# A change to a kernel

A Trainium2 kernel in Tile. Each change is traced through the code before it is run; then its result is given, and at the end why.

## The inputs

From the reference program:

~~~python
D_MODEL = 1024
BATCH = 1
SEQ = 256
DEPTH = 1
D_MIX = D_MODEL
ATT_WIDTH = D_MIX // 2
POOL_WIDTH = D_MIX - ATT_WIDTH
HEAD_DIM = 64
N_HEADS = ATT_WIDTH // HEAD_DIM
IDX_HEADS = 4
IDX_DIM = 64
IDX_ROPE_DIM = 32
INDEX_TOPK = 256
POOL_WINDOWS = (2, 4, 8, 16)
N_POOL_GROUPS = len(POOL_WINDOWS)
POOL_CH = POOL_WIDTH // N_POOL_GROUPS
D_FF = 2816
ROPE_THETA = 10000.0
NORM_EPS = 1e-6
Q_BLOCK = 128
IN_SPLITS = (ATT_WIDTH, ATT_WIDTH, ATT_WIDTH, IDX_HEADS * IDX_DIM, IDX_DIM, IDX_HEADS, POOL_WIDTH)
IN_COLS = sum(IN_SPLITS)
CHUNK = 128
A_WIDTH = D_MODEL
A_HEADS = 8
A_HEAD_DIM = A_WIDTH // A_HEADS
B_WIDTH = D_MODEL
B_GROUPS = 16
B_GROUP_DIM = B_WIDTH // B_GROUPS
CONV_WIDTH = 3
D_FF_2 = ((8 * D_MODEL // 3 + 127) // 128) * 128
N_IN = 2 * A_WIDTH + 3 * B_WIDTH + 2 * D_MODEL
EPS = 1e-6
_drawn_inputs = setup_inputs
def setup_inputs(seed=0):
    out = dict(first_inputs(seed))
    for name, value in second_inputs(seed + 1).items():
        if name != "x":
            out[name + "_2"] = value
    return out
def setup_inputs(seed=0):
    import zlib
    import numpy as np
    out = dict(_drawn_inputs(seed))
    spreads = {}
    factors = {'ffn1_norm': 2.995,
     'q_norm': 8.0,
     'k_norm': 8.0,
     'ffn2_norm': 6.077,
     'sgu_norm_2': 36.528,
     'sgu_b_2': 33.128,
     'ffn2_norm_2': 29.32,
     'pool_scale': 3.932,
     'ffn1_norm_2': 8.0,
     'mix_norm_2': 4.77}
    for name, (base, spread) in spreads.items():
        noise = np.random.default_rng([zlib.crc32(name.encode()), seed]).standard_normal(out[name].shape)
        drawn = base * np.exp(spread * noise) if base else spread * noise
        out[name] = __import__('jax').numpy.asarray(drawn.astype(out[name].dtype))
    for name, factor in factors.items():
        out[name] = (out[name] * factor).astype(out[name].dtype)
    return out
~~~

## The kernel

This version passes the check below.

~~~python
from contextlib import ExitStack, contextmanager
import numpy as np
import concourse.bacc as bacc
import concourse.bass as bass
import concourse.tile as tile
from concourse import mybir
from concourse.bass_utils import run_bass_kernel_spmd
F32 = mybir.dt.float32
F32R = mybir.dt.float32r
AF = mybir.ActivationFunctionType
ALU = mybir.AluOpType
AX = mybir.AxisListType
PSUM = bass.MemoryType.PSUM
P = 128
T = 256
D = 1024
KD = D // P
FF = 2816
KF = FF // P
HD = 64
NH = 8
EPS = 1e-6
NORMS = ("ffn1_norm", "mix_norm", "ffn2_norm", "ffn1_norm_2", "mix_norm_2", "ffn2_norm_2", "final_norm_2")
WINDOWS = (2, 4, 8, 16)
TOPK = 64
NEG = -3.0e38
TAKEN = -3.3e38
TAKEN_EDGE = -3.2e38
MASKED = -1.0e30
WARM = 14
ORDER = "eeaa2a2aa2a2a44bb4b4bbdbdbdddddddddd"
class Block:
    def __init__(self, ctx, tc, a, out):
        self.tc, self.nc, self.a, self.out = tc, tc.nc, a, out
        pool = lambda name, bufs, **k: ctx.enter_context(tc.tile_pool(name=name, bufs=bufs, **k))
        self.const = pool("const", 1)
        self.raw = pool("raw", 2)
        self.wsp = pool("wsp", 3)
        self.big = pool("big", 1)
        self.work = pool("work", 2)
        self.small = pool("small", 4)
        self.psum = pool("psum", 1, space=PSUM)
        self.banks = 0
        self.turn = self.spare = False
        self.late = []
    def bank(self, tag, shape=(P, 512)):
        return self.psum.tile(list(shape), F32, tag=tag, name=tag, bufs={"acc": 5, "tmp": 3}[tag])
    def side(self, shape):
        return self.ps(shape) if self.spare else self.bank("tmp", shape)
    def ps(self, shape=(P, 512)):
        self.banks += 1
        return self.bank("acc" if self.banks % 8 < 5 else "tmp", shape)
    def weights(self, src):
        self.turn = not self.turn and self.spare
        raw = self.block() if self.turn else self.raw.tile([P, 2048], F32, tag="raw", name="raw")
        raw = raw[:, : src.shape[1]]
        self.nc.sync.dma_start(raw, src)
        return self.parts(raw)
    def parts(self, raw):
        hi = self.wsp.tile([P, 2048], F32R, tag="whi", name="whi")[:, : raw.shape[1]]
        lo = self.wsp.tile([P, 2048], F32R, tag="wlo", name="wlo")[:, : raw.shape[1]]
        self.split(hi, lo, raw)
        return hi, lo
    def split(self, hi, lo, x):
        self.nc.scalar.activation(hi, x, AF.Copy)
        self.nc.vector.tensor_tensor(lo, x, hi.bitcast(F32), op=ALU.subtract)
    def mm3(self, ps, a, b, start, stop):
        mm = self.nc.tensor.matmul
        mm(ps, lhsT=a[0], rhs=b[0], start=start, stop=False)
        mm(ps, lhsT=a[0], rhs=b[1], start=False, stop=False)
        mm(ps, lhsT=a[1], rhs=b[0], start=False, stop=stop)
    def both(self, x):
        return x[:, 0, :], x[:, 1, :]
    def mm(self, ps, a, b, start=True, stop=True):
        self.nc.tensor.matmul(ps, lhsT=a, rhs=b, start=start, stop=stop)
    def rsqrt(self, out, in_, scale):
        n = in_.shape[1]
        v = self.small.tile([P, 32], F32, tag="var", name="var")[:, :n]
        self.nc.vector.tensor_scalar(v, in_, scale, EPS, op0=ALU.mult, op1=ALU.add)
        self.nc.gpsimd.tensor_tensor(out, v, self.mhalf[:, :n], op=ALU.pow)
    @contextmanager
    def stage(self, blocks, spare=False):
        with self.tc.tile_pool(name="blocks", bufs=blocks) as self.blocks:
            self.spare = spare
            yield
            self.turn = self.spare = False
    def flush(self, passed=99):
        late, self.late = self.late, []
        for n, f in late:
            if n > passed:
                self.late.append((n - passed, f))
            else:
                f()
    def later(self, f, n=1):
        self.late.append((n, f))
    def rows(self, accs, w, x, k0, nk, last, n=512, tiles=(0, 1)):
        for t in tiles:
            for k in range(k0, k0 + nk):
                s = slice((k - k0) * n, (k - k0) * n + n)
                self.mm3(accs[t][:, :n], self.both(x[:, k, :, t * P : t * P + P]), (w[0][:, s], w[1][:, s]), k == 0, k == last)
    def token_major(self, accs, src, n, c):
        self.rows(accs, self.weights(src[c]), self.hT, 4 * c, 4, KD - 1, n)
    def combined(self, dst, x):
        tt = self.nc.vector.tensor_tensor
        whole = self.block().rearrange("p (k t) -> p k t", t=T)
        tt(whole, x[:, :, 0, :].bitcast(F32), x[:, :, 1, :].bitcast(F32), op=ALU.add)
        (x11, x21), (x12, x22) = [[whole[:, 4 * c : 4 * c + 4, t * P : t * P + P] for t in range(2)] for c in range(2)]
        s = self.block().rearrange("p (k t) -> p k t", t=P)
        s1, s2, s3, s4 = [s[:, 4 * i : 4 * i + 4, :] for i in range(4)]
        tt(s1, x21, x22, op=ALU.subtract)
        tt(s2, x11, s1, op=ALU.subtract)
        tt(s3, x21, x11, op=ALU.subtract)
        tt(s4, x12, s2, op=ALU.subtract)
        yield
        self.split(dst[:, :, 0, :], dst[:, :, 1, :], s)
    def block(self, src=None):
        b = self.blocks.tile([P, 2048], F32, tag="block", name="block")
        if src is not None:
            self.nc.gpsimd.dma_start(b, src)
        return b
    def quad(self, pool, b, x, xc):
        nc, tt = self.nc, self.nc.vector.tensor_tensor
        of_x = lambda c, t: lambda k: self.both(x[:, 4 * c + k, :, t * P : t * P + P])
        of_xc = lambda i: lambda k: self.both(xc[:, 4 * i + k, :, :])
        def product(left, w):
            ps = self.bank("tmp")
            for k in range(4):
                c = slice(k * 512, k * 512 + 512)
                self.mm3(ps, left(k), (w[0][:, c], w[1][:, c]), k == 0, k == 3)
            return ps
        p = lambda tag: pool.tile([P, 512], F32, tag=tag, name=tag)
        def copy(ps, tag):
            y = p(tag)
            nc.scalar.activation(y, ps, AF.Copy)
            return y
        more = lambda w, src: nc.gpsimd.dma_start(w, src, accum_op=ALU.add)
        (b11, b12), (b21, b22) = b
        w12 = self.block(b12)
        more(w12, b22)
        w11, w22, w21 = self.block(b11), self.block(b22), self.block(b21)
        y11 = copy(product(of_x(0, 0), self.parts(w11)), "p1")
        more(w11, b12)
        yield
        p7 = copy(product(of_xc(2), self.parts(w12)), "p7")
        yield
        y12 = copy(product(of_xc(3), self.parts(w22)), "p3")
        yield
        y21 = p("p2")
        tt(y21, product(of_x(1, 0), self.parts(w21)), y11, op=ALU.add)
        y11, v = y21, y11
        yield
        p5 = copy(product(of_xc(0), self.parts(w11)), "p5")
        yield
        tt(w11, w11, w22, op=ALU.add)
        tt(v, product(of_xc(1), self.parts(w11)), v, op=ALU.subtract)
        yield
        tt(w11, w11, w21, op=ALU.add)
        w = self.parts(w11)
        ps = product(of_x(1, 1), w)
        tt(p7, p7, v, op=ALU.add)
        tt(v, v, p5, op=ALU.add)
        tt(p5, p7, p5, op=ALU.add)
        tt(p7, ps, p7, op=ALU.subtract)
        return y11, p7, y12, v, p5
    def turned(self, dst, x, k):
        for t in range(2):
            n = x[t].shape[1] // P
            pt = self.side((P, 4, P))
            for i in range(n):
                self.nc.tensor.transpose(pt[:, i, :], x[t][:, i * P : i * P + P], self.ident)
            s = slice(t * P, t * P + P)
            self.split(dst[:, k : k + n, 0, s], dst[:, k : k + n, 1, s], pt[:, :n, :])
    def gain(self, norm, k):
        return self.gains[:, NORMS.index(norm) * KD + k :][:, :1]
    def feed(self, k, x, norm):
        g = self.gain(norm, k)
        hi, lo = self.both(self.hT[:, k, :, :])
        self.nc.scalar.activation(hi, x, AF.Copy, scale=g)
        self.nc.vector.scalar_tensor_tensor(lo, x, g, hi.bitcast(F32), op0=ALU.mult, op1=ALU.subtract)
    def squares(self, t, f):
        if f == 0:
            self.sq = self.small.tile([P, 2, 2], F32, tag="sq", name="sq") if t == 0 else self.sq
        junk = self.work.tile([P, 512], F32, tag="junk", name="junk", bufs=1)
        self.nc.scalar.activation(junk, self.X[t][:, f * 512 : f * 512 + 512], AF.Square, accum_out=self.sq[:, f, t : t + 1])
    def rstd(self):
        tot = self.small.tile([P, 2], F32, tag="tot", name="tot")
        self.nc.vector.tensor_tensor(tot, self.sq[:, 0, :], self.sq[:, 1, :], op=ALU.add)
        r = self.small.tile([P, 2], F32, tag="rstd", name="rstd")
        self.rsqrt(r, tot, 1.0 / D)
        return r
    def row(self, r):
        pr = self.ps()
        for t in range(2):
            dg = self.m2.tile([P, P], F32, tag="dg", name="dg", bufs=2)
            self.nc.vector.tensor_scalar(dg, self.ident, r[:, t : t + 1], None, op0=ALU.mult)
            self.mm(pr[:, t * P : t * P + P], self.ones, dg)
        R = self.m2.tile([P, T], F32, tag="R", name="R", bufs=2)
        self.nc.scalar.activation(R, pr[:, :T], AF.Copy)
        return R
    def add(self, accs, f, scale, following, tiles=(0, 1)):
        nc = self.nc
        s = slice(f * 512, f * 512 + 512)
        for t in tiles:
            x = self.X[t][:, s]
            nc.vector.scalar_tensor_tensor(x, accs[t], scale, x, op0=ALU.mult, op1=ALU.add)
        if following is None:
            return
        for t in tiles:
            self.squares(t, f)
        if following == "final_norm_2":
            return
        if f == 0:
            self.hT = self.big.tile([P, KD, 2, T], F32R, tag="hT", name="hT")
        def pair(k):
            pt = self.side((P, 2, T))
            for i in range(2):
                for t in range(2):
                    nc.tensor.transpose(pt[:, i, t * P : t * P + P], self.X[t][:, (k + i) * P : (k + i) * P + P], self.ident)
            for i in range(2):
                self.feed(k + i, pt[:, i, :], following)
        for k in (4 * f, 4 * f + 2):
            self.later(lambda k=k: pair(k), 3)
    def warm_up(self):
        ps = self.bank("tmp")
        for _ in range(WARM):
            self.mm(ps[:, :P], self.ones, self.ones)
    def cold_start(self, accs, src):
        nc, a = self.nc, self.a
        self.hT = self.big.tile([P, KD, 2, T], F32R, tag="hT", name="hT")
        for c in range(2):
            w = []
            for i in range(2):
                raw = self.block()
                hi = self.wsp.tile([P, 2048], F32R, tag="whi", name="whi")
                lo = self.wsp.tile([P, 2048], F32R, tag="wlo", name="wlo")
                w.append((raw, hi, lo))
            for i, k in [(i, k) for k in range(4) for i in range(2)] if c == 0 else [(i, k) for i in range(2) for k in range(4)]:
                kd, s = 4 * c + k, slice(k * 512, k * 512 + 512)
                raw, hi, lo = w[i]
                if i == 0 and k % 2 == 0:
                    xT = self.work.tile([P, 2, T], F32, tag="pr", name="xT", bufs=4)
                    nc.sync.dma_start(xT, a["xT"][:, kd : kd + 2, :])
                (nc.scalar if kd + i == 0 else nc.sync).dma_start(raw[:, s], src[i, c][:, s])
                if kd + i == 0:
                    first = self.small.tile([P, 1], F32, tag="tot1", name="first")
                    nc.scalar.activation(first, self.ones[:, :1], AF.Silu)
                if i == 0:
                    self.feed(kd, xT[:, k % 2, :], "ffn1_norm")
                self.split(hi[:, s], lo[:, s], raw[:, s])
                for t in range(2):
                    self.mm3(accs[i][t], self.both(self.hT[:, kd, :, t * P : t * P + P]), (hi[:, s], lo[:, s]), kd == 0, kd == KD - 1)
                if c == 1 and i == 0 and k == 3:
                    nc.sync.dma_start(self.ident, a["ident"])
                    for t in range(2):
                        nc.sync.dma_start(self.X[t], a["x"][t])
        for t in range(2):
            for f in range(2):
                self.squares(t, f)
    def ffn(self, n, following, first=False):
        nc, a = self.nc, self.a
        gu, d, d_end = a[f"gu{n}"], a[f"d{n}"], a[f"de{n}"]
        with self.stage(4), self.tc.tile_pool(name="act", bufs=1) as pool:
            act = pool.tile([P, KF, 2, T], F32R, tag="act", name="act")
            xc = pool.tile([P, 16, 2, P], F32R, tag="xc", name="xc")
            r = None
            def silu(gs):
                sgs = []
                for t in range(2):
                    sg = self.work.tile([P, 512], F32, tag="sg", name="sg")[:, : gs[t].shape[1]]
                    nc.scalar.activation(sg, gs[t], AF.Silu, scale=r[:, t : t + 1])
                    sgs.append(sg)
                return sgs
            def gated(j, sgs, us):
                prs = []
                for t in range(2):
                    pr = self.work.tile([P, 512], F32, tag="pr", name="pr", bufs=4)[:, : us[t].shape[1]]
                    nc.vector.scalar_tensor_tensor(pr, us[t], r[:, t : t + 1], sgs[t], op0=ALU.mult, op1=ALU.mult)
                    prs.append(pr)
                self.later(lambda: self.turned(act, prs, 4 * j), 4)
            two = lambda: [self.bank("acc") for _ in range(2)]
            def eight(j):
                G = two()
                self.token_major(G, gu[2 * j], 512, 0)
                yield
                self.token_major(G, gu[2 * j], 512, 1)
                sgs = silu([x[:, :T] for x in G] if j == 5 else G)
                if j < 5:
                    yield
                    U = two()
                    self.token_major(U, gu[2 * j + 1], 512, 0)
                    yield
                    self.token_major(U, gu[2 * j + 1], 512, 1)
                gated(j, sgs, [x[:, T:] for x in G] if j == 5 else U)
            def seven(j):
                y11, y21, y12, x, y22 = yield from self.quad(pool, [[gu[2 * j + i, c] for i in range(2)] for c in range(2)], self.hT, xc)
                def rest():
                    tt = nc.vector.tensor_tensor
                    tt(y12, y12, x, op=ALU.add)
                    gated(j, silu([y11, y21]), [y12, y22])
                self.later(rest, 3)
            def down():
                for f in range(2):
                    accs = two()
                    w = lambda c: self.weights(d[f, c] if c < 5 else d_end[f])
                    rows = lambda c, w, last, **k: self.rows(accs, w, act, 4 * c, 4 if c < 5 else 2, last, **k)
                    split = f == 1 and following == "final_norm_2"
                    order = (0, 1, 2, 4, 5, 3) if f == 0 else range(4 if split else 6)
                    for c in order:
                        if f or c:
                            yield
                        rows(c, w(c), 15 if f == 0 else KF - 1)
                    if split:
                        ws = [w(4), w(5)]
                        for t in range(2):
                            for c in (4, 5):
                                rows(c, ws[c - 4], KF - 1, tiles=[t])
                            self.add(accs, f, 0.5, following, [t])
                    else:
                        self.add(accs, f, 0.5, following)
            G, U = two(), two()
            if first:
                self.cold_start((G, U), gu)
            else:
                self.token_major(G, gu[0], 512, 0)
                self.flush()
                self.token_major(U, gu[1], 512, 0)
                self.flush()
                self.token_major(G, gu[0], 512, 1)
            r = self.rstd()
            if not first:
                self.token_major(U, gu[1], 512, 1)
            gated(0, silu(G), U)
            combined = self.combined(xc, self.hT)
            next(combined)
            steps = {"a": seven(1), "b": seven(3), "2": eight(2), "4": eight(4), "e": eight(5), "d": down()}
            for step in ORDER:
                next(steps[step], None)
                self.flush(1 if step in "ab" else 2)
                next(combined, None)
    def rope(self, dst, src, C, S, heads, half):
        nc = self.nc
        t1 = self.m1.tile([P, heads, 2 * half], F32, tag="rope1", name="rope1", bufs=2)
        nc.vector.tensor_tensor(t1, src, C[:, None, :].to_broadcast([P, heads, 2 * half]), op=ALU.mult)
        t2 = self.m1.tile([P, heads, 2 * half], F32, tag="rope2", name="rope2", bufs=2)
        for i in range(2):
            o, s = slice(i * half, i * half + half), slice(half - i * half, 2 * half - i * half)
            nc.vector.tensor_tensor(t2[:, :, o], src[:, :, s], S[:, None, o].to_broadcast([P, heads, half]), op=ALU.mult)
        nc.vector.tensor_tensor(dst, t1, t2, op=ALU.add)
    def mixer1_tables(self):
        nc, a, c1 = self.nc, self.a, self.c1
        load = lambda name, shape, engine=None: self.load(c1, name, shape, engine)
        self.cosi, self.sini = load("cosi", [P, 2, 32]), load("sini", [P, 2, 32])
        cosq, sinq = load("cosq", [P, 2, 64]), load("sinq", [P, 2, 64])
        self.causal, self.ncausal = load("causal", [P, 2, T], nc.gpsimd), load("ncausal", [P, 2, T], nc.gpsimd)
        self.band, self.pw = load("band", [P, 4, 384], nc.gpsimd), load("pool_w", [P, 4, P], nc.gpsimd)
        self.pscale = load("pool_scale", [P, 4], nc.gpsimd)
        self.tabs = {}
        for n in ("q", "k"):
            g = c1.tile([P, HD], F32, tag=f"{n}g", name=f"{n}g")
            nc.sync.dma_start(g, a[f"{n}_norm"].to_broadcast([P, HD]))
            C = c1.tile([P, 2, HD], F32, tag=f"{n}C", name=f"{n}C")
            S = c1.tile([P, 2, HD], F32, tag=f"{n}S", name=f"{n}S")
            nc.vector.tensor_tensor(C, cosq, g[:, None, :].to_broadcast([P, 2, HD]), op=ALU.mult)
            for i in range(2):
                o, s = slice(i * 32, i * 32 + 32), slice(32 - i * 32, 64 - i * 32)
                nc.vector.tensor_tensor(S[:, :, o], sinq[:, :, o], g[:, None, s].to_broadcast([P, 2, 32]), op=ALU.mult)
            self.tabs[n] = (C, S)
    def mixer1(self, following):
        nc, a = self.nc, self.a
        NI = 324
        order = [0, 2, 4, 6, 1, 3, 5, 7]
        accs = {}
        def products(name, c, n=512):
            if c == 0:
                accs[name] = [self.ps() for _ in range(2)]
            self.token_major(accs[name], a[f"w_{name}"], n, c)
        products("idx", 0, NI)
        self.flush()
        products("q", 0)
        products("idx", 1, NI)
        rt = self.rstd()
        self.mixer1_tables()
        rr = self.small.tile([P, 2], F32, tag="rr", name="rr")
        nc.vector.tensor_tensor(rr, rt, rt, op=ALU.mult)
        nc.vector.tensor_scalar(rr, rr, 1.0 / HD, None, op0=ALU.mult)
        qiT, wi = [], []
        kiT = self.m1.tile([P, T], F32, tag="kiT", name="kiT")
        for t in range(2):
            r, pi = rt[:, t : t + 1], accs["idx"][t]
            R = self.m1.tile([P, NH, HD], F32, tag="ro", name="R", bufs=2)
            nc.scalar.activation(R[:, 0:5, :], pi[:, 0:320].rearrange("p (h d) -> p h d", d=HD), AF.Copy, scale=r)
            w = self.m1.tile([P, 4], F32, tag="wi", name="wi", bufs=2)
            nc.vector.tensor_scalar(w, pi[:, 320:324], r, 0.5 * HD ** -0.5, op0=ALU.mult, op1=ALU.mult)
            wi.append(w)
            self.rope(R[:, 0:5, 0:32], R[:, 0:5, 0:32], self.cosi[:, t, :], self.sini[:, t, :], 5, 16)
            nc.vector.tensor_copy(R[:, 5, :], R[:, 4, :])
            pt = self.ps((P, 3, P))
            for i in range(3):
                nc.tensor.transpose(pt[:, i, :], R[:, 2 * i : 2 * i + 2, :].rearrange("p h d -> p (h d)"), self.ident)
            qT = self.m1.tile([P, 2, P], F32, tag="qiT", name="qiT", bufs=2)
            nc.scalar.activation(qT, pt[:, 0:2, :], AF.Copy)
            nc.scalar.activation(kiT[:, t * P : t * P + P], pt[:, 2, :], AF.Copy)
            qiT.append(qT)
        products("q", 1)
        left = []
        for t in range(2):
            n = P * (t + 1)
            acc = self.m1.tile([P, T], F32, tag="score", name="score", bufs=2)[:, :n]
            for h in range(4):
                s = slice((h % 2) * HD, (h % 2) * HD + HD)
                pr = self.ps()
                self.mm(pr[:, :n], qiT[t][s, h // 2, :], kiT[s, :n])
                rel = self.m1.tile([P, T], F32, tag="rel", name="rel", bufs=2)[:, :n]
                nc.scalar.activation(rel, pr[:, :n], AF.Relu)
                if h == 0:
                    nc.scalar.activation(acc, rel, AF.Copy, scale=wi[t][:, 0:1])
                else:
                    nc.vector.scalar_tensor_tensor(acc, rel, wi[t][:, h : h + 1], acc, op0=ALU.mult, op1=ALU.add)
            nc.vector.tensor_tensor(acc, acc, self.causal[:, t, :n], op=ALU.min)
            left.append(acc)
        def take(t, rounds):
            for _ in range(rounds):
                m8 = self.small.tile([P, 8], F32, tag="m8", name="m8")
                nc.vector.max(m8, left[t])
                new = self.m1.tile([P, T], F32, tag=f"left{t}", name="left", bufs=2)[:, : left[t].shape[1]]
                nc.vector.match_replace(new, m8, left[t], TAKEN)
                left[t] = new
        rounds = TOPK // 8
        take(0, rounds)
        products("k", 0)
        take(1, rounds // 2)
        def heads(n):
            rs, ros = [], []
            for t in range(2):
                src = accs[n][t].rearrange("p (h d) -> p h d", d=HD)
                ss = self.small.tile([P, NH], F32, tag="ss8", name="ss8")
                for h in range(NH):
                    sq = self.m1.tile([P, HD], F32, tag="sqh", name="sqh", bufs=2)
                    nc.scalar.activation(sq, src[:, h, :], AF.Square, accum_out=ss[:, h : h + 1])
                r = self.small.tile([P, NH], F32, tag=f"r8{n}", name="r8")
                self.rsqrt(r, ss, rr[:, t : t + 1])
                ro = self.m1.tile([P, NH, HD], F32, tag="ro", name="ro", bufs=2)
                self.rope(ro, src, self.tabs[n][0][:, t, :], self.tabs[n][1][:, t, :], NH, 32)
                nc.vector.tensor_scalar(r, r, rt[:, t : t + 1], HD ** -0.5 if n == "q" else 1.0, op0=ALU.mult, op1=ALU.mult)
                if n == "k":
                    for h in range(NH):
                        nc.scalar.activation(ro[:, h, :], ro[:, h, :], AF.Copy, scale=r[:, h : h + 1])
                rs.append(r)
                ros.append(ro)
            return rs, ros
        qk = self.m1.tile([P, 2, 4, T], F32, tag="qk", name="qk")
        def turn(n, ros):
            dT = qk[:, n == "k", :, :]
            for t in range(2):
                pt = self.ps((P, 4, P))
                for i in range(4):
                    nc.tensor.transpose(pt[:, i, :], ros[t][:, 2 * i : 2 * i + 2, :].rearrange("p h d -> p (h d)"), self.ident)
                nc.scalar.activation(dT[:, :, t * P : t * P + P], pt, AF.Copy)
            return dT
        rq, ros = heads("q")
        products("k", 1)
        take(1, rounds - rounds // 2)
        bias = []
        for t in range(2):
            n = P * (t + 1)
            b = self.m1.tile([P, T], F32, tag="bias", name="bias", bufs=2)[:, :n]
            nc.vector.scalar_tensor_tensor(b, left[t], TAKEN_EDGE, self.ncausal[:, t, :n], op0=ALU.is_gt, op1=ALU.max)
            nc.vector.tensor_scalar(b, b, MASKED, None, op0=ALU.mult)
            bias.append(b)
        qT = turn("q", ros)
        def values(n):
            v = self.m1.tile([P, 2, 512], F32, tag=f"{n}s", name=f"{n}s")
            for t in range(2):
                if n == "v":
                    nc.scalar.activation(v[:, t, :], accs[n][t], AF.Copy, scale=rt[:, t : t + 1])
                else:
                    nc.vector.tensor_scalar(v[:, t, :], accs[n][t], rt[:, t : t + 1], None, op0=ALU.mult)
            return v
        _, ros = heads("k")
        products("v", 0)
        products("v", 1)
        kT = turn("k", ros)
        V = values("v")
        products("u", 0)
        Es, sums = [], []
        for t in range(2):
            n = P * (t + 1)
            per = 512 // n
            L = self.m1.tile([P, NH, n], F32, tag=f"L{t}", name="L")
            mx = self.small.tile([P, NH], F32, tag="mx", name="mx")
            for h0 in range(0, NH, per):
                pl = self.ps((P, per, n))
                for i in range(per):
                    h = order[h0 + i]
                    s = slice((h % 2) * HD, (h % 2) * HD + HD)
                    self.mm(pl[:, i, :], qT[s, h // 2, t * P : t * P + P], kT[s, h // 2, :n])
                for i in range(per):
                    nc.vector.tensor_tensor_reduce(L[:, h0 + i, :], pl[:, i, :], bias[t], 1.0, NEG, ALU.add, ALU.max, mx[:, h0 + i : h0 + i + 1])
            for i in range(2):
                m = mx[:, 4 * i : 4 * i + 4]
                nc.vector.scalar_tensor_tensor(m, m, -1.0, rq[t][:, i::2], op0=ALU.mult, op1=ALU.mult)
            sm = self.small.tile([P, NH], F32, tag="sm", name="sm")
            for h in range(NH):
                nc.scalar.activation(L[:, h, :], L[:, h, :], AF.Exp, bias=mx[:, h : h + 1],
                                     scale=rq[t][:, order[h] : order[h] + 1], accum_out=sm[:, h : h + 1])
            Es.append(L)
            sums.append(sm)
        products("u", 1)
        U = values("u")
        mT = [None, self.m1.tile([P, 4, 2, T], F32R, tag="qk", name="mT")]
        def means():
            pls = []
            for i in range(2):
                pp = self.ps((P, 2, T))
                for j in range(2):
                    g = 2 * i + j
                    c = slice(g * P, g * P + P)
                    self.mm(pp[:, j, :], U[:, 0, c], self.band[:, g, 0:T], True, False)
                    self.mm(pp[:, j, P:T], U[:, 1, c], self.band[:, g, T : T + P], False, True)
                pl = self.m1.tile([P, 2, T], F32, tag="pl", name="pl", bufs=2)
                nc.scalar.activation(pl, pp, AF.Copy)
                pls.append(pl)
            return pls
        def pooled(pls):
            for g in range(4):
                p2 = self.ps()
                self.mm(p2[:, :T], self.pw[:, g, :], pls[g // 2][:, g % 2, :])
                hi, lo = self.both(mT[1][:, g, :, :])
                scale = self.pscale[:, g : g + 1]
                nc.scalar.activation(hi, p2[:, :T], AF.Copy, scale=scale)
                nc.vector.scalar_tensor_tensor(lo, p2[:, :T], scale, hi.bitcast(F32), op0=ALU.mult, op1=ALU.subtract)
        def project(half, f):
            accs = [self.ps() for _ in range(2)]
            w = self.weights(a["w_out"][2 * half + f])
            for t in range(2):
                self.rows(accs, w, mT[half], 0, 4, 3, tiles=[t])
                self.flush()
            self.add(accs, f, 1.0, None if half else following)
        ETs = self.big.tile([P, 3 * NH, P], F32, tag="hT", name="ETs")
        def turned(t):
            E = Es[t]
            ET = ETs[:, 8 * t : 16 + 8 * t, :]
            blocks = [(h, b) for h in range(NH) for b in range(t + 1)]
            for i0 in range(0, len(blocks), 4):
                pt = self.ps((P, 4, P))
                for i in range(4):
                    h, b = blocks[i0 + i]
                    nc.tensor.transpose(pt[:, i, :], E[:, h, b * P : b * P + P], self.ident)
                if i0 % 8:
                    nc.vector.tensor_copy(ET[:, i0 : i0 + 4, :], pt)
                else:
                    nc.scalar.activation(ET[:, i0 : i0 + 4, :], pt, AF.Copy)
            return ET
        def attend(t, ET):
            rc = self.small.tile([P, 4, 2], F32, tag="rc", name="rc")
            nc.vector.reciprocal(rc.rearrange("p i j -> p j i"), sums[t].rearrange("p (j i) -> p j i", i=4))
            rc = rc.rearrange("p i j -> p (i j)")
            po = self.ps((P, NH, HD))
            for h in range(NH):
                hd = order[h]
                for b in range(t + 1):
                    self.mm(po[:, hd, :], ET[:, h * (t + 1) + b, :], V[:, b, hd * HD : hd * HD + HD], b == 0, b == t)
            O = self.m1.tile([P, NH, HD], F32, tag="ro", name="O", bufs=2)
            nc.vector.tensor_tensor(O, po, rc[:, :, None].to_broadcast([P, NH, HD]), op=ALU.mult)
            return O
        def out(t, O):
            pt = self.ps((P, 4, P))
            for i in range(4):
                nc.tensor.transpose(pt[:, i, :], O[:, 2 * i : 2 * i + 2, :].rearrange("p h d -> p (h d)"), self.ident)
            s = slice(t * P, t * P + P)
            self.split(mT[0][:, :, 0, s], mT[0][:, :, 1, s], pt)
        ET = turned(0)
        pls = means()
        O = attend(0, ET)
        pooled(pls)
        ET = turned(1)
        mT[0] = self.m1.tile([P, 4, 2, T], F32R, tag="L1", name="mT")
        project(1, 0)
        out(0, O)
        O = attend(1, ET)
        project(1, 1)
        out(1, O)
        project(0, 0)
        project(0, 1)
    def mixer2_tables(self):
        load = lambda name, shape: self.load(self.c2, name, shape, self.nc.gpsimd)
        self.sw, self.sb, self.cw = load("sgu_w", [P, 8, P]), load("sgu_b", [P, 8]), load("conv_w", [P, 8, 3])
        self.sn = self.c2.tile([P, D], F32, tag="sn", name="sn")
        self.nc.gpsimd.dma_start(self.sn, self.a["sgu_norm"].to_broadcast([P, D]))
    def mixer2(self, following):
        nc, a, m2 = self.nc, self.a, self.m2
        def halves(name, f, accs, x, flush=False):
            for c in range(2):
                self.rows(accs, self.weights(a[name][f, c]), x, 4 * c, 4, KD - 1)
                if flush and c == 0:
                    self.flush()
        gv = m2.tile([P, 2, D], F32, tag="gv", name="gv")
        pv = [[self.ps() for _ in range(2)] for _ in range(2)]
        for f in range(2):
            self.rows(pv[f], self.weights(a["w_v2"][f, 0]), self.hT, 0, 4, KD - 1)
            self.flush()
        for f in range(2):
            self.rows(pv[f], self.weights(a["w_v2"][f, 1]), self.hT, 4, 4, KD - 1)
            if f == 0:
                rt = self.rstd()
                self.mixer2_tables()
                sw, sn, cw, sb = self.sw, self.sn, self.cw, self.sb
            for t in range(2):
                nc.scalar.activation(gv[:, t, f * 512 : f * 512 + 512], pv[f][t], AF.Gelu_apprx_tanh, scale=rt[:, t : t + 1])
        for t in range(2):
            ss = self.small.tile([P, 2], F32, tag="ss", name="ss")
            for f in range(2):
                junk = self.work.tile([P, 512], F32, tag="junk", name="junk", bufs=1)
                nc.scalar.activation(junk, gv[:, t, f * 512 : f * 512 + 512], AF.Square, accum_out=ss[:, f : f + 1])
            tot = self.small.tile([P, 1], F32, tag="tot1", name="tot")
            nc.vector.tensor_tensor(tot, ss[:, 0:1], ss[:, 1:2], op=ALU.add)
            r = self.small.tile([P, 1], F32, tag="r1", name="r1")
            self.rsqrt(r, tot, 1.0 / D)
            nc.vector.scalar_tensor_tensor(gv[:, t, :], gv[:, t, :], r, sn, op0=ALU.mult, op1=ALU.mult)
        R = self.row(rt)
        R2 = m2.tile([P, T], F32, tag="R2", name="R2")
        nc.vector.tensor_tensor(R2, R, R, op=ALU.mult)
        def scaled(ps, by):
            x = self.m2.tile([P, T], F32, tag="gn", name="gn", bufs=2)
            nc.vector.tensor_tensor(x, ps[:, :T], by, op=ALU.mult)
            return x
        def column(w, i):
            ps = self.ps()
            for k in range(KD):
                s = slice(i * D + k * P, i * D + k * P + P)
                self.mm3(ps[:, :T], (w[0][:, s], w[1][:, s]), self.both(self.hT[:, k, :, :]), k == 0, k == KD - 1)
            return ps
        yb = m2.tile([P, KD, 2, T], F32R, tag="yb", name="yb")
        for j in range(KD):
            w = self.weights(a["w_cx"][j])
            if j % 2 == 0:
                wb = self.weights(a["w_b2"][j // 2])
            gc = scaled(column(w, 0), R2)
            px = column(w, 1)
            tt = m2.tile([P, T + 2], F32, tag="tt", name="tt", bufs=2)
            nc.gpsimd.memset(tt[:, 0 : T + 2 : T + 1], 0.0)
            nc.vector.tensor_tensor(tt[:, 1 : T + 1], px[:, :T], gc, op=ALU.mult)
            cv = m2.tile([P, T], F32, tag="cv", name="cv", bufs=2)
            nc.vector.tensor_scalar(cv, tt[:, 0:T], cw[:, j, 0:1], None, op0=ALU.mult)
            for i in (1, 2):
                nc.vector.scalar_tensor_tensor(cv, tt[:, i : i + T], cw[:, j, i : i + 1], cv, op0=ALU.mult, op1=ALU.add)
            pb = column(wb, j % 2)
            z = m2.tile([P, T], F32, tag="zb", name="z", bufs=2)
            nc.vector.tensor_tensor(z, scaled(pb, R), cv, op=ALU.mult)
            self.split(yb[:, j, 0, :], yb[:, j, 1, :], z)
        ya = m2.tile([P, KD, 2, T], F32R, tag="ya", name="ya")
        def spatial(f):
            pu = [self.ps() for _ in range(2)]
            halves("w_u2", f, pu, self.hT, flush=True)
            zs = []
            for t in range(2):
                u = self.work.tile([P, 512], F32, tag="sg", name="u")
                nc.scalar.activation(u, pu[t], AF.Gelu_apprx_tanh, scale=rt[:, t : t + 1])
                pg = self.ps((P, 4, P))
                for i in range(4):
                    self.mm(pg[:, i, :], sw[:, 4 * f + i, :], gv[:, t, (4 * f + i) * P : (4 * f + i) * P + P])
                z = self.work.tile([P, 512], F32, tag="pr", name="z", bufs=4)
                for i in range(4):
                    s = slice(i * P, i * P + P)
                    nc.vector.scalar_tensor_tensor(z[:, s], pg[:, i, :], sb[:, 4 * f + i : 4 * f + i + 1], u[:, s], op0=ALU.add, op1=ALU.mult)
                zs.append(z)
            self.later(lambda: self.turned(ya, zs, 4 * f))
        spatial(0)
        spatial(1)
        mT = [m2.tile([P, 4, 2, T], F32R, tag=tag, name="mT") for tag in ("gv", "mT")]
        for f in range(2):
            parts = []
            for name, proj, y in (("w_gb2", "w_pb2", yb), ("w_ga2", "w_pa2", ya)):
                pg = [self.ps() for _ in range(2)]
                halves(name, f, pg, self.hT, flush=True)
                ss = []
                for t in range(2):
                    s = m2.tile([P, 512], F32, tag="s", name="s", bufs=3)
                    nc.scalar.activation(s, pg[t], AF.Sigmoid, scale=rt[:, t : t + 1])
                    ss.append(s)
                py = [self.ps() for _ in range(2)]
                halves(proj, f, py, y)
                for t in range(2):
                    m = self.work.tile([P, 512], F32, tag="pr", name="m", bufs=4)
                    nc.vector.tensor_tensor(m, py[t], ss[t], op=ALU.mult)
                    parts.append(m)
            for t in range(2):
                nc.vector.tensor_tensor(parts[t], parts[t], parts[2 + t], op=ALU.add)
            self.later(lambda parts=parts, f=f: self.turned(mT[f], parts[:2], 0))
        accs = [[self.ps() for _ in range(2)] for _ in range(2)]
        for f in range(2):
            for c in range(2):
                w = self.weights(a["w_out_2"][f, c])
                for t in range(2):
                    for k in range(4):
                        c4 = slice(k * 512, k * 512 + 512)
                        self.mm3(accs[f][t], self.both(mT[c][:, k, :, t * P : t * P + P]), (w[0][:, c4], w[1][:, c4]),
                                 k + c == 0, k + 4 * c == KD - 1)
                if c == 0:
                    self.flush()
            self.add(accs[f], f, 1.0, following)
    def load(self, pool, name, shape, engine=None):
        t = pool.tile(shape, F32, tag=name, name=name)
        (engine or self.nc.sync).dma_start(t, self.a[name])
        return t
    def run(self):
        nc, a, tc = self.nc, self.a, self.tc
        self.ones = self.const.tile([P, P], F32, name="ones")
        nc.gpsimd.memset(self.ones, 1.0)
        self.mhalf = self.const.tile([P, 32], F32, name="mhalf")
        nc.gpsimd.memset(self.mhalf, -0.5)
        self.X = [self.const.tile([P, D], F32, name=f"X{t}") for t in range(2)]
        self.gains = self.load(self.const, "gains", [P, len(NORMS) * KD], nc.scalar)
        self.ident = self.const.tile([P, P], F32, name="ident")
        self.warm_up()
        self.ffn(1, "mix_norm", first=True)
        with self.stage(2, True), tc.tile_pool(name="c1", bufs=1) as self.c1, tc.tile_pool(name="m1", bufs=1) as self.m1:
            self.mixer1("ffn2_norm")
        self.ffn(2, "ffn1_norm_2")
        self.ffn(3, "mix_norm_2")
        with self.stage(2, True), tc.tile_pool(name="c2", bufs=1) as self.c2, tc.tile_pool(name="m2", bufs=1) as self.m2:
            self.mixer2("ffn2_norm_2")
        self.ffn(4, "final_norm_2")
        fg = self.raw.tile([P, 2048], F32, tag="raw", name="fg")[:, :D]
        nc.sync.dma_start(fg, a["final"].to_broadcast([P, D]))
        for t in range(2):
            y = self.raw.tile([P, 2048], F32, tag="raw", name="y")[:, :D]
            tot = self.small.tile([P, 1], F32, tag="tot1", name="tot")
            nc.vector.tensor_tensor(tot, self.sq[:, 0, t : t + 1], self.sq[:, 1, t : t + 1], op=ALU.add)
            r = self.small.tile([P, 1], F32, tag="r1", name="r1")
            self.rsqrt(r, tot, 1.0 / D)
            for f in range(2):
                s = slice(f * 512, f * 512 + 512)
                nc.vector.tensor_tensor(y[:, s], self.X[t][:, s], fg[:, s], op=ALU.mult)
            for f in range(2):
                s = slice(f * 512, f * 512 + 512)
                if f:
                    nc.vector.tensor_scalar(y[:, s], y[:, s], r, None, op0=ALU.mult)
                else:
                    nc.scalar.activation(y[:, s], y[:, s], AF.Copy, scale=r)
                (nc.scalar if f == 0 and t == 1 else nc.sync).dma_start(self.out[t * P : t * P + P, s], y[:, s])
def _constants():
    pos = np.arange(T, dtype=np.float32)
    def tables(half):
        inv = np.float32(10000.0) ** (-np.arange(half, dtype=np.float32) / np.float32(half))
        ang = pos[:, None] * inv[None, :].astype(np.float32)
        c, s = np.cos(ang).astype(np.float32), np.sin(ang).astype(np.float32)
        rows = lambda z: np.ascontiguousarray(z.reshape(2, P, 2 * half).transpose(1, 0, 2))
        return rows(np.concatenate([c, c], 1)), rows(np.concatenate([-s, s], 1))
    out = {"ident": np.eye(P, dtype=np.float32)}
    out["cosi"], out["sini"] = tables(16)
    out["cosq"], out["sinq"] = tables(32)
    seen = (np.arange(T)[None, :] <= np.arange(T)[:, None]).reshape(2, P, T).transpose(1, 0, 2)
    out["causal"] = np.where(seen, np.float32(-NEG), np.float32(NEG)).astype(np.float32)
    out["ncausal"] = np.where(seen, 0.0, 1.0).astype(np.float32)
    s, t = np.arange(T)[:, None], np.arange(T)[None, :]
    band = np.zeros((4, T, T), np.float32)
    for g, w in enumerate(WINDOWS):
        inside = (s <= t) & (s > t - w)
        band[g] = np.where(inside, np.float32(1.0) / np.minimum(t + 1, w).astype(np.float32), 0.0) - (s == t)
    out["band"] = np.concatenate([band[:, :P, :], band[:, P:, P:]], 2).transpose(1, 0, 2)
    return {k: np.ascontiguousarray(v, dtype=np.float32) for k, v in out.items()}
def _by_tile(*ws):
    parts = [w.reshape(KD, P, -1, P).transpose(2, 1, 0, 3) for w in ws]
    return np.stack(parts, 2).reshape(parts[0].shape[0], P, -1)
def _by_rows(w, k):
    return w.reshape(-1, k, P, w.shape[1]).transpose(0, 2, 1, 3).reshape(-1, P, k * w.shape[1])
def _chunks(w):
    return np.stack([_by_rows(w[:, i : i + 512], 4) for i in range(0, w.shape[1], 512)])
def _gate_up(g, u):
    cols = [m[:, i : i + 512] for i in range(0, FF - T, 512) for m in (g, u)]
    return _chunks(np.concatenate([*cols, g[:, FF - T :], u[:, FF - T :]], 1))
def _layout(i):
    i = {k: np.asarray(v) for k, v in i.items()}
    one = {k: (v[0] if k not in ("x", "final_norm_2") else v) for k, v in i.items()}
    out = {"x": i["x"][0].reshape(2, P, D), "xT": i["x"][0].T.reshape(KD, P, T).transpose(1, 0, 2)}
    downs = [one["ffn1_w_down"], one["ffn2_w_down"], one["ffn1_w_out_2"], one["ffn2_w_out_2"]]
    gates = [(one[f"ffn{s}_w_gate"], one[f"ffn{s}_w_up"]) for s in "12"]
    gates += [(w[:, :FF], w[:, FF:]) for w in (one["ffn1_w_in_2"], one["ffn2_w_in_2"])]
    for n, (gu, w) in enumerate(zip(gates, downs), 1):
        out[f"gu{n}"] = _gate_up(*gu)
        out[f"d{n}"] = _chunks(w[: 20 * P])
        out[f"de{n}"] = np.stack([_by_rows(w[20 * P :, f * 512 : f * 512 + 512], 2)[0] for f in range(2)])
    w = one["w_in"]
    q, k, v, qi, ki, wi, u = np.split(w, np.cumsum([512, 512, 512, 256, 64, 4]), axis=1)
    out["w_idx"] = _by_rows(np.concatenate([qi, ki, wi], 1), 4)
    for n, m in (("q", q), ("k", k), ("v", v), ("u", u)):
        out[f"w_{n}"] = _by_rows(m, 4)
    out["w_out"] = np.concatenate([_chunks(one["w_out"][:512])[:, 0], _chunks(one["w_out"][512:])[:, 0]])
    out["pool_w"] = one["pool_w"].transpose(1, 0, 2)
    out["pool_scale"] = one["pool_scale"].reshape(4, P).T
    w = one["w_in_2"]
    u, v, gb, gc, xb, ga, gbb = np.split(w, 7, axis=1)
    for n, m in (("w_v2", v), ("w_u2", u), ("w_ga2", ga), ("w_gb2", gbb), ("w_pa2", one["w_proj_a_2"]),
                 ("w_pb2", one["w_proj_b_2"]), ("w_out_2", one["w_out_2"])):
        out[n] = _chunks(m)
    out["w_b2"] = _by_tile(gb).reshape(4, 2, P, D).transpose(0, 2, 1, 3).reshape(4, P, 2 * D)
    out["w_cx"] = _by_tile(gc, xb)
    out["sgu_w"] = one["sgu_w_2"].transpose(2, 0, 1)
    out["sgu_norm"] = one["sgu_norm_2"].reshape(1, D)
    out["sgu_b"] = one["sgu_b_2"].T
    out["conv_w"] = one["conv_w_2"].reshape(3, 8, P).transpose(2, 1, 0)
    out["final"] = one["final_norm_2"].reshape(1, D)
    out["gains"] = np.concatenate([one[n].reshape(KD, P).T for n in NORMS], 1)
    for n in ("q_norm", "k_norm"):
        out[n] = one[n].reshape(1, HD)
    return {k: np.ascontiguousarray(v) for k, v in out.items()}
def kernel(**inputs):
    arrays = {**_layout(inputs), **_constants()}
    nc = bacc.Bacc("TRN2", target_bir_lowering=False, num_devices=1)
    a = {n: nc.dram_tensor(f"in_{n}", v.shape, F32, kind="ExternalInput").ap() for n, v in arrays.items()}
    out = nc.dram_tensor("out", (T, D), F32, kind="ExternalOutput").ap()
    with tile.TileContext(nc) as tc, ExitStack() as ctx:
        Block(ctx, tc, a, out).run()
    r = run_bass_kernel_spmd(nc, [{f"in_{n}": v for n, v in arrays.items()}], core_ids=[0])
    return r.results[0]["out"].reshape(1, T, D)
~~~

## The check

Each version is built for the chip and then run in the instruction-level simulator with its race detector on. The run must end, and the outputs must be finite and agree with the reference within bounds. A version can fail by a data race, a semaphore race, a deadlock, NaN or inf, wrong values, a read of memory that it has not written, or a refusal by the build. The simulator fills memory that was never written with NaN and refuses most reads of bytes that still belong to an earlier tile. Tile gives a tile its slot at its first write; tiles of one tag take their slots in the order in which the code first writes them, while other ready work may be reordered; a deadlock over slots is found when the kernel is built.

## Change 1, to the kernel above

~~~diff
--- before.py
+++ after.py
@@ -29,6 +29,7 @@
 MASKED = -1.0e30
 WARM = 14
 ORDER = "eeaa2a2aa2a2a44bb4b4bbdbdbdddddddddd"
+ORDER_1 = "ee2aa2a2aa2aa44bb4b4bdbdbbdddddddddd"
 class Block:
     def __init__(self, ctx, tc, a, out):
         self.tc, self.nc, self.a, self.out = tc, tc.nc, a, out
@@ -220,6 +221,27 @@
                 self.feed(k + i, pt[:, i, :], following)
         for k in (4 * f, 4 * f + 2):
             self.later(lambda k=k: pair(k), 3)
+    def ending(self):
+        nc = self.nc
+        self.fg = self.block()[:, :D]
+        nc.sync.dma_start(self.fg, self.a["final"].to_broadcast([P, D]))
+        self.half = self.small.tile([P, 2], F32, tag="tot", name="half")
+        nc.vector.tensor_scalar(self.half, self.sq[:, 0, :], 1.0 / D, EPS, op0=ALU.mult, op1=ALU.add)
+        self.y = [self.block()[:, :D] for _ in range(2)]
+        for t in range(2):
+            nc.vector.tensor_tensor(self.y[t][:, :512], self.X[t][:, :512], self.fg[:, :512], op=ALU.mult)
+    def finish(self, t):
+        nc, y = self.nc, self.y[t]
+        v = self.small.tile([P, 1], F32, tag="tot1", name="v")
+        nc.vector.scalar_tensor_tensor(v, self.sq[:, 1, t : t + 1], 1.0 / D, self.half[:, t : t + 1], op0=ALU.mult, op1=ALU.add)
+        r = self.small.tile([P, 1], F32, tag="r1", name="r1")
+        nc.gpsimd.tensor_tensor(r, v, self.mhalf[:, :1], op=ALU.pow)
+        nc.vector.tensor_tensor(y[:, 512:], self.X[t][:, 512:], self.fg[:, 512:], op=ALU.mult)
+        nc.scalar.activation(y[:, :512], y[:, :512], AF.Copy, scale=r)
+        nc.vector.tensor_scalar(y[:, 512:], y[:, 512:], r, None, op0=ALU.mult)
+        for f, queue in ((0, nc.scalar), (1, nc.sync)):
+            s = slice(f * 512, f * 512 + 512)
+            queue.dma_start(self.out[t * P : t * P + P, s], y[:, s])
     def warm_up(self):
         ps = self.bank("tmp")
         for _ in range(WARM):
@@ -310,11 +332,13 @@
                             yield
                         rows(c, w(c), 15 if f == 0 else KF - 1)
                     if split:
+                        self.ending()
                         ws = [w(4), w(5)]
                         for t in range(2):
                             for c in (4, 5):
                                 rows(c, ws[c - 4], KF - 1, tiles=[t])
                             self.add(accs, f, 0.5, following, [t])
+                            self.finish(t)
                     else:
                         self.add(accs, f, 0.5, following)
             G, U = two(), two()
@@ -333,7 +357,7 @@
             combined = self.combined(xc, self.hT)
             next(combined)
             steps = {"a": seven(1), "b": seven(3), "2": eight(2), "4": eight(4), "e": eight(5), "d": down()}
-            for step in ORDER:
+            for step in ORDER_1 if first else ORDER:
                 next(steps[step], None)
                 self.flush(1 if step in "ab" else 2)
                 next(combined, None)
@@ -354,17 +378,20 @@
         self.causal, self.ncausal = load("causal", [P, 2, T], nc.gpsimd), load("ncausal", [P, 2, T], nc.gpsimd)
         self.band, self.pw = load("band", [P, 4, 384], nc.gpsimd), load("pool_w", [P, 4, P], nc.gpsimd)
         self.pscale = load("pool_scale", [P, 4], nc.gpsimd)
-        self.tabs = {}
+        self.heads_of = {}
         for n in ("q", "k"):
             g = c1.tile([P, HD], F32, tag=f"{n}g", name=f"{n}g")
             nc.sync.dma_start(g, a[f"{n}_norm"].to_broadcast([P, HD]))
-            C = c1.tile([P, 2, HD], F32, tag=f"{n}C", name=f"{n}C")
-            S = c1.tile([P, 2, HD], F32, tag=f"{n}S", name=f"{n}S")
-            nc.vector.tensor_tensor(C, cosq, g[:, None, :].to_broadcast([P, 2, HD]), op=ALU.mult)
-            for i in range(2):
-                o, s = slice(i * 32, i * 32 + 32), slice(32 - i * 32, 64 - i * 32)
-                nc.vector.tensor_tensor(S[:, :, o], sinq[:, :, o], g[:, None, s].to_broadcast([P, 2, 32]), op=ALU.mult)
-            self.tabs[n] = (C, S)
+            self.heads_of[n] = (cosq, sinq, g)
+    def tables_of(self, n):
+        nc, (cosq, sinq, g) = self.nc, self.heads_of[n]
+        C = self.c1.tile([P, 2, HD], F32, tag=f"{n}C", name=f"{n}C")
+        S = self.c1.tile([P, 2, HD], F32, tag=f"{n}S", name=f"{n}S")
+        nc.vector.tensor_tensor(C, cosq, g[:, None, :].to_broadcast([P, 2, HD]), op=ALU.mult)
+        for i in range(2):
+            o, s = slice(i * 32, i * 32 + 32), slice(32 - i * 32, 64 - i * 32)
+            nc.vector.tensor_tensor(S[:, :, o], sinq[:, :, o], g[:, None, s].to_broadcast([P, 2, 32]), op=ALU.mult)
+        return C, S
     def mixer1(self, following):
         nc, a = self.nc, self.a
         NI = 324
@@ -431,6 +458,7 @@
         take(1, rounds // 2)
         def heads(n):
             rs, ros = [], []
+            C, S = self.tables_of(n)
             for t in range(2):
                 src = accs[n][t].rearrange("p (h d) -> p h d", d=HD)
                 ss = self.small.tile([P, NH], F32, tag="ss8", name="ss8")
@@ -440,7 +468,7 @@
                 r = self.small.tile([P, NH], F32, tag=f"r8{n}", name="r8")
                 self.rsqrt(r, ss, rr[:, t : t + 1])
                 ro = self.m1.tile([P, NH, HD], F32, tag="ro", name="ro", bufs=2)
-                self.rope(ro, src, self.tabs[n][0][:, t, :], self.tabs[n][1][:, t, :], NH, 32)
+                self.rope(ro, src, C[:, t, :], S[:, t, :], NH, 32)
                 nc.vector.tensor_scalar(r, r, rt[:, t : t + 1], HD ** -0.5 if n == "q" else 1.0, op0=ALU.mult, op1=ALU.mult)
                 if n == "k":
                     for h in range(NH):
@@ -721,24 +749,6 @@
         with self.stage(2, True), tc.tile_pool(name="c2", bufs=1) as self.c2, tc.tile_pool(name="m2", bufs=1) as self.m2:
             self.mixer2("ffn2_norm_2")
         self.ffn(4, "final_norm_2")
-        fg = self.raw.tile([P, 2048], F32, tag="raw", name="fg")[:, :D]
-        nc.sync.dma_start(fg, a["final"].to_broadcast([P, D]))
-        for t in range(2):
-            y = self.raw.tile([P, 2048], F32, tag="raw", name="y")[:, :D]
-            tot = self.small.tile([P, 1], F32, tag="tot1", name="tot")
-            nc.vector.tensor_tensor(tot, self.sq[:, 0, t : t + 1], self.sq[:, 1, t : t + 1], op=ALU.add)
-            r = self.small.tile([P, 1], F32, tag="r1", name="r1")
-            self.rsqrt(r, tot, 1.0 / D)
-            for f in range(2):
-                s = slice(f * 512, f * 512 + 512)
-                nc.vector.tensor_tensor(y[:, s], self.X[t][:, s], fg[:, s], op=ALU.mult)
-            for f in range(2):
-                s = slice(f * 512, f * 512 + 512)
-                if f:
-                    nc.vector.tensor_scalar(y[:, s], y[:, s], r, None, op0=ALU.mult)
-                else:
-                    nc.scalar.activation(y[:, s], y[:, s], AF.Copy, scale=r)
-                (nc.scalar if f == 0 and t == 1 else nc.sync).dma_start(self.out[t * P : t * P + P, s], y[:, s])
 def _constants():
     pos = np.arange(T, dtype=np.float32)
     def tables(half):
~~~

### Trace

1. Hunks in diff order:
- A new string `ORDER_1`.
- New `ending`: three tiles of tag `block`, one `small` tile `half` under tag `tot`, a DMA of `final`, and products for columns 0-511.
- New `finish(t)`: `v` (tag `tot1`), `r` (tag `r1`), scaling of both halves of `y`, two output DMAs.
- `down` calls `ending` before `ws`, and `finish(t)` after each `self.add(accs, f, 0.5, following, [t])`.
- The loop runs `ORDER_1 if first else ORDER`.
- `mixer1_tables` keeps `(cosq, sinq, g)`. `tables_of(n)` builds C and S in `c1`, called from `heads`.
- The tail of `run` is removed.

2. Does `ORDER_1` drive every generator to its end? `eight(5)` has one yield, so 2 calls. `eight(2)` and `eight(4)` have three yields, so 4 calls each. `quad` has six yields, so `seven` needs 7. `down` without split needs 6 + 6 = 12. In `ee2aa2a2aa2aa44bb4b4bdbdbbdddddddddd` the counts are e 2, 2 four, a 2+1+2+2 = 7, 4 four, b 2+1+1+1+2 = 7, d 1+1+10 = 12. All match.

3. Does `down` read any part of `act` before `turned` is traced? For f = 0 the chunk order is (0, 1, 2, 4, 5, 3).
- j=0: entered at 4; the first e leaves 2, the second e runs it.
- j=5: entered in the second e, 4 to 2; the following "2" runs it. It writes `act` 20-21.
- j=2: entered at the fourth "2", left at 2; next a leaves 1, next a runs it.
- j=1: `rest` enters at the seventh a with 3, left at 2; the first "4" runs it and enters `turned` at 4; the second "4" leaves 2, b leaves 1, b runs it.
- j=4: entered at the fourth "4", left at 2; b leaves 1, the first d's flush runs it.
- j=3: `rest` enters at the seventh b, left at 2; the third d's flush runs it and enters `turned` at 4; the fourth d leaves 2, the fifth d's flush runs it.
The first d reads chunk 0, the second chunk 1, the third chunk 2, the fourth chunk 4, the fifth chunk 5, the sixth chunk 3. Chunk 3 is the tightest: written in the flush just before the sixth d. Every chunk is written before its read.

4. Is `xc` filled before the first a? `next(combined)` before the loop traces the subtractions, and `next(combined, None)` after the first e traces `self.split(dst...)`. The first a is the fourth step, so the writer is in place.

5. Can the new interleaving exhaust a tag? The two `sg` slots are held from the second to the fourth step of an `eight`. For `eight(2)` the steps between are a, 2, aa, and no `silu` runs there. `rest` of j=1 runs its `silu` and `gated` in the flush after the first "4", before the second "4" takes `sg`. `rest` of j=3 comes after `eight(4)` has ended. For `pr` (4 slots), j=0 and j=5 hold two each at the second e, and j=0 is consumed in that flush; afterwards no more than two pairs are pending. For `acc` (5 banks), an `eight` holds at most G and U, four, and `down` opens its pair only after the fourth "4" has consumed U in `gated`. The p tags have one slot each: seven(3) starts writing `p1` after j=1's `rest` has read the old ones. No circular wait arises.

6. Could the next `hT`, in one `big` slot, be written while b still needs the old one? The first `add` with f = 0 comes at the end of the sixth d. The seventh b precedes the third d, so all old readers are traced earlier.

7. Are three `block` tiles available in `ending`? `stage(4)` gives four slots. The preceding users are seven(3)'s `w12`, `w11`, `w22`, `w21`, and their last reader is the seventh b's `self.parts(w11)` and sums. `ending` is reached in the tenth call of `down`, well after. `self.spare` is False in this stage, so `weights` takes `raw`, not `block`. The `fg` DMA on the sync queue therefore waits only for earlier work, and the later `raw` loads behind it complete no cycle.

8. Does `ending` read written bytes? `self.sq` is [P, 2, 2], indexed (f, t). The f = 0 `add` runs `squares(0, 0)` and `squares(1, 0)`, which write `sq[:, 0, 0:2]`, and that is exactly what `half` reads. `self.X[t][:, :512]` was finalised by the same `add`. `fg` comes from its DMA, whose source broadcast is the old one. `y` columns 0-511 are written here.

9. Does `finish(t)` read before write? `squares(t, 1)` inside the `add` for that t writes `sq[:, 1, t]` first; columns 512-1023 of `X[t]` come from the same `add`. For t = 0, `sq[:, 1, 1]` is still unwritten but not read. The result is v = sq1/D + (sq0/D + EPS), equal to the old variance up to rounding. `mhalf` is SBUF, and the Pool `pow` has SBUF operands only, so the Trainium skill's bar on GpSimd touching PSUM is respected. `y[:, 512:]` is written before the scale.

10. Do ACT and DVE collide in `y`? They scale columns 0-511 and 512-1023. Each half is multiplied first, then scaled, then sent by one DMA; Tile tracks those accesses and places the waits. The four DMAs cover rows `t * P` and both halves, which is all of `out`. `squares` and `finish` lie inside `stage`, so `blocks` is still open.

11. Do the small tags stand? `half` has the [P, 2] shape of `tot` and four slots; no later `rstd` asks for it. `v` and `r` match the shapes of `tot1` and `r1`. No pool grows.

12. In `tables_of`, C and S keep tags `qC`, `qS`, `kC`, `kS`, each written once in the open `c1`. `cosq`, `sinq` and `g` have their own one-slot tags and stay alive. The two loop trips write S columns 0-31 and 32-63, so `rope` reads complete rows. `heads("q")` and `heads("k")` both run after `mixer1_tables`. No reference to `self.tabs` remains in the edited lines.

13. The removed tail took its waits with its own tiles, and nothing later reads its `raw` tiles. The riskiest access is the sixth d's read of `act` 12-15 under `ORDER_1`; the fifth d's `self.flush(1 if step in "ab" else 2)` writes it in time. Next is `finish`'s use of `half`, closed by the f = 0 `squares`. No fault was found, and a pass is forecast.

Verdict before the run: it passes the check (chance of passing: 93 in 100).

### Result

The version passed the check. It also gave the right result on a Trainium2 chip.

## Why change 1 passed

A near version deadlocked:

~~~text
DeadlockException: Deadlock detected!
Tile sg_815 (needed by I-816, InstActivation from kernel.py::292) is waiting for a slot of tag 'sg' (without tag= or offset=, a tile's tag is its name) of pool 'work' (bufs=2); all of that tag's slots are held by sg_756, sg_758.
Tile p7_869 (needed by I-870, InstActivation from kernel.py::135) is waiting for a slot of tag 'p7' (without tag= or offset=, a tile's tag is its name) of pool 'act' (bufs=1); all of that tag's slots are held by p7_536.
[cut]
~~~

From that version to this one:

~~~diff
--- before.py
+++ after.py
@@ -30,5 +30,5 @@
 WARM = 14
 ORDER = "eeaa2a2aa2a2a44bb4b4bbdbdbdddddddddd"
-ORDER_1 = "ee22aa2a2aa4a4a4bb4bdbdbbdbddddddddd"
+ORDER_1 = "ee2aa2a2aa2aa44bb4b4bdbdbbdddddddddd"
 class Block:
     def __init__(self, ctx, tc, a, out):
~~~

The easiest place to break is tag `sg`, which has two slots (`work`, bufs=2). `silu` in `eight(4)` fills both at its second step, and they are released only when `gated` reads them at its fourth. The deferred `rest` of `seven(1)` calls `silu` too, so it must run outside that span. In `ORDER_1` the seventh a is the thirteenth step. It enters `rest` at 3, its own flush leaves 2, and the flush after the first "4" runs it. The second "4" takes `sg` only after that.

The near order puts the seventh a between the second and third "4". `rest` then runs in the flush after the third "4", while `eight(4)` still holds both slots, and the `gated` that frees them is traced only at the fourth "4". The message fits: `sg_815` waits, held by `sg_756` and `sg_758` (likely `eight(4)`'s pair). `p7_869` is likely `seven(3)`'s copy, behind `p7_536`, which `rest` must still read. The rule, from the check's text: tiles of one tag are first written in the order in which the code writes them. That order also keeps the freeing `gated` of `eight(4)` from being moved ahead: its `pr` tiles come after the `pr` tiles of `rest`, and those need the `sg` tiles that `rest` is waiting for. The near version was stopped at build, so nothing of it reached a chip.

The trace in hindsight. The forecast was right. Step 5 decided it: `rest` of j=1 runs "in the flush after the first "4", before the second "4" takes `sg`", and the recount agrees. One phrase there is too wide: `sg` held "from the second to the fourth step of an `eight`" is false for `eight(5)`, which has two steps and calls `silu` and `gated` both in its second. The verdict is untouched. The counts in step 2 (2, 4, 4, 7, 7, 12; 36 in all) and the flush countdowns of step 3 recount correctly. The closing step ranked the read of `act` 12-15 as riskiest, whereas the near version broke on the `sg` span; the trace had checked that span but not ranked it first. The pass settles the doubts over the new ending and the moved tables, and the chip result was also right.

To carry over. When a step-order string is changed around deferred work, count each deferred call down to the flush that runs it, and check that it takes no slot of a tag whose slots are all held by a step whose freeing reader is traced later.
